# A change to a kernel

A Trainium2 kernel in raw Bass. Each change is traced through the code before it is run; then its result is given, and at the end why.

## The inputs

From the reference program:

~~~python
D_MODEL = 1024
BATCH = 1
SEQ = 512
DEPTH = 2
EPS_RMS = 1e-6
EPS_LN = 1e-5
W_CONV = D_MODEL
CONV_K = 31
W_POOL = D_MODEL
POOL_WINDOWS = (2, 4, 8, 16)
POOL_GROUPS = len(POOL_WINDOWS)
POOL_GW = W_POOL // POOL_GROUPS
W_EVEN_IN = 3 * W_CONV + 2 * W_POOL
W_EVEN_MIX = W_CONV + W_POOL
LRU_HEADS = 12
LRU_HD = 128
W_LRU = LRU_HEADS * LRU_HD
LRU_CONV_K = 4
LRU_C = 8.0
N_EVEN = (DEPTH + 1) // 2
N_ODD = DEPTH // 2
N_A_LAYERS = DEPTH // 2
N_B_LAYERS = DEPTH - N_A_LAYERS
SSM_GROUP = 16
SSM_GROUPS = D_MODEL // SSM_GROUP
SSM_STATE = 64
SSM_CHUNK = 128
DT_MIN = 1e-3
DT_MAX = 1e-1
HEAD_DIM = 64
N_HEADS = D_MODEL // HEAD_DIM
N_KV_HEADS = N_HEADS // 4
GQA_GROUP = N_HEADS // N_KV_HEADS
WINDOW = 128
ATTN_BLOCK = 128
ROPE_THETA = 500000.0
ROT_DIM = HEAD_DIM // 4
D_FF = 4 * D_MODEL
PLE_DIM = 256
RMS_EPS = 1e-6
NEG_INF = -1e30
_drawn_inputs = setup_inputs
def setup_inputs(seed=0):
    out = dict(first_inputs(seed))
    for name, value in second_inputs(seed + 1).items():
        if name != "x":
            out[name + "_2"] = value
    return out
def setup_inputs(seed=0):
    import zlib
    import numpy as np
    out = dict(_drawn_inputs(seed))
    spreads = {}
    factors = {'norm_even': 4.147,
     'conv_a_b': 8.0,
     'ln_a_g': 8.0,
     'ln_a_b': 8.0,
     'pool_b': 8.0,
     'norm_odd': 6.184,
     'b_rg': 8.0,
     'b_ig': 8.0,
     'norm_mix_2': 6.611,
     'ssm_lambda_re_2': 64.0,
     'ssm_log_dt_2': 2.714,
     'ssm_b_re_2': 3.684,
     'ssm_b_im_2': 3.704,
     'ssm_c_re_2': 3.753,
     'ssm_c_im_2': 3.718,
     'kv_norm_2': 8.0,
     'attn_sinks_2': 24.665,
     'norm_ple_2': 8.0,
     'norm_final_2': 7.99}
    for name, (base, spread) in spreads.items():
        noise = np.random.default_rng([zlib.crc32(name.encode()), seed]).standard_normal(out[name].shape)
        drawn = base * np.exp(spread * noise) if base else spread * noise
        out[name] = __import__('jax').numpy.asarray(drawn.astype(out[name].dtype))
    for name, factor in factors.items():
        out[name] = (out[name] * factor).astype(out[name].dtype)
    return out
~~~

## The kernel

This version passes the check below. Parts that the changes do not touch are left out, as marked.

~~~python
import math
from contextlib import ExitStack
import numpy as np
import concourse.bass as bass
from concourse import mybir
F32 = mybir.dt.float32
F32R = mybir.dt.float32r
ALU = mybir.AluOpType
ACT = mybir.ActivationFunctionType
AX = mybir.AxisListType
T = 512
NC8 = 8
PI = math.pi
TWO_PI_HI = 6.28125
TWO_PI_MID = float(np.float32(2 * PI - 6.28125))
TWO_PI_LO = float(np.float32(2 * PI - 6.28125 - TWO_PI_MID))
ROUND = 12582912.0
VECS = [
    ("norm_even", 8), ("conv_a_w", 31 * 8), ("conv_a_b", 8), ("ln_a_g", 8), ("ln_a_b", 8),
    ("pool_b", 8), ("pool_scale", 8), ("norm_odd", 8), ("conv_c_w", 4 * 12), ("conv_c_b", 12),
    ("b_rg", 12), ("b_ig", 12), ("lru_lambda", 12), ("final_norm", 8), ("norm_mix", 16),
    ("ssm_d", 8), ("kv_norm", 8), ("norm_mlp", 16), ("norm_ple", 16), ("norm_final", 8),
    ("sinks", 16),
]
VCOL = {}
_at = 0
for _n, _c in VECS:
    VCOL[_n] = _at
    _at += _c
# ... lines 30 to 37 stand in the diff
    def stage(self, name):
        self.sem, self.n = self.k.semaphore(f"{self.name}_{name}"), 0
    def wait(self, *tokens):
        for t in tokens:
            if isinstance(t, (list, tuple)) and not (len(t) == 2 and isinstance(t[1], int)):
                self.wait(*t)
                continue
            if t is None:
                continue
            sem, value = t
            if self.seen.get(sem, 0) < value:
                self.seen[sem] = value
                self.items.append(("wait", sem, value))
    def __call__(self, fn, *tokens, quiet=False):
        self.wait(*tokens)
        if quiet:
            self.items.append(("op", fn, None, 0))
            return None
        self.n += 1
        self.items.append(("op", fn, self.sem, 1))
        return (self.sem, self.n)
    @property
    def last(self):
# ... lines 61 to 63 left out
        self.ap, self.free = ap, []
class Ring:
    def __init__(self, aps):
        self.slots = [Slot(a) for a in aps]
    def take(self):
        return self.slots.pop(0)
    def give(self, s, *tokens):
        s.free = list(tokens)
        self.slots.append(s)
# ... lines 73 to 75 left out
        self.free = []
        self.ready = {}
class Builder:
# ... lines 79 to 95 left out
    def load(self, dst, src, *tokens, sem):
        self.sp.wait(*tokens)
# ... lines 98 to 101 left out
        self.sp.items.append(("op", lambda e: e.dma_start(dst, src), sem, 16))
        return (sem, self.dma_n[sem])
    def fence(self):
        return [e.last for e in self.engines if e.last]
    def weights_init(self, raw, hi, lo, dram):
# ... lines 107 to 109 left out
        for _ in range(self.NR):
# ... lines 111 to 119 left out
    def _split(self):
# ... lines 121 to 127 left out
        self.hi_tok[i] = self.act(lambda e: e.activation(hi, raw, ACT.Copy), self.raw_tok[i], done)
        self.lo_tok[i] = self.pool(
            lambda e: e.tensor_tensor(lo, raw, hi.bitcast(F32), ALU.subtract), self.hi_tok[i], done)
        self._dma()
    def weights(self, what):
        i = len(self.used)
        self.used.append(what)
        if self.dry:
            self.order.append(what)
# ... lines 137 to 147 left out
    def mm3(self, out, wh, wl, xh, xl, start, stop, *tokens, last=False):
        self.pe.wait(*tokens)
        self.pe(lambda e: e.matmul(out, wh, xh, start=start, stop=False), quiet=True)
        self.pe(lambda e: e.matmul(out, wl, xh, start=False, stop=False), quiet=True)
        return self.pe(lambda e: e.matmul(out, wh, xl, start=False, stop=stop), quiet=not last)
    def linear(self, what, x, chunks, bank, wait_x=True):
# ... lines 154 to 156 left out
        self.pe.wait(bank.free, self.hi_tok[i], self.lo_tok[i])
        for n, c in enumerate(chunks):
            ws = slice(n * 128, n * 128 + 128)
            tok = self.mm3(bank.ap[:, :], wh[:, ws], wl[:, ws], x.hi[:, c, :], x.lo[:, c, :],
                           n == 0, n == len(chunks) - 1, x.ready[c], last=n == len(chunks) - 1)
        self.unit_done(i, tok)
        return tok
    def emit(self, block):
        def run(q, sems):
            def go(eng):
                for it in q.items:
                    if it[0] == "wait":
                        eng.wait_ge(sems[it[1]], it[2])
# ... lines 170 to 179 left out
def program(nc, ctx, k, D, stop=None):
    pe, act, dve, pool = k.pe, k.act, k.dve, k.pool
    def sb(name, shape, dt=F32, c=ctx):
        return c.enter_context(nc.sbuf_tensor(name, shape, dt))
    H = sb("H", [128, 8, T])
# ... lines 185 to 188 left out
    CO = sb("CO", [128, NCC])
# ... lines 190 to 198 left out
    BK = Ring(banks)
    TR = Ring([TMP[:, i, :] for i in range(NT)])
    ident = CO[:, 0:128]
    def vec(name, c):
        return VE[:, VCOL[name] + c:VCOL[name] + c + 1]
    k.stage("init")
    t_ve = k.load(VE[:, :], D["vecs"], sem="d_ve")
    t_h = [k.load(H[:, c, :], D["xT"][c], sem=f"d_h{c}") for c in range(8)]
# ... lines 207 to 210 left out
    H_tok = list(t_h)
    H_rd = [[] for _ in range(8)]
    pe.wait(t_ones, t_co)
    act.wait(t_ve)
    dve.wait(t_ve, t_co)
# ... lines 216 to 231 left out
    def stat_a(eps):
        b = BK.take()
        pe.wait(sumsq.tok, b.free)
# ... lines 235 to 241 left out
    def stat_b(tok):
        b = BK.take()
        pe.wait(tok, b.free)
        for j in range(4):
            t = pe(lambda e, j=j: e.matmul(b.ap[:, j * 128:j * 128 + 128], SM[:, 8 + j:9 + j].to_broadcast([128, 128]),
                                           ident, start=True, stop=True), quiet=j < 3)
# ... lines 248 to 258 left out
        dst.ready[c] = [a, d]
# ... lines 260 to 264 left out
        dst.ready[c] = [a, d]
# ... lines 266 to 268 left out
        for dst, name, off in outs:
# ... lines 270 to 272 left out
        H_tok[c] = dve(lambda e: e.tensor_tensor(H[:, c, :], H[:, c, :], src, ALU.add), toks, H_tok[c], H_rd[c])
        return H_tok[c]
    def bg(n):
        for _ in range(n):
# ... lines 277 to 296 left out
    def gate(b, t, lag, s, ts, dst, c):
        g, sg = TR.take(), TR.take()
# ... lines 299 to 306 left out
    def done(name):
        if stop != name:
            return False
        for c in range(8):
            k.load(D["out"][c], H[:, c, :], H_tok[c], sem="d_out")
        k.sp.wait(("d_out", k.dma_n["d_out"]))
        return True
    k.stage("even")
    scope = ExitStack()
# ... lines 316 to 339 left out
    for c in range(8):
# ... lines 341 to 343 left out
        def glu(rs, rt, b=bg_, t=t_g, st=st):
# ... lines 345 to 349 left out
        bv = BK.take()
        t_v = k.linear(("in_even", 0, c), P0, range(8), bv)
        def val(rs, rt, b=bv, t=t_v, st=st, c=c):
            s = st["s"]
            v = TR.take()
            d = scale_psum(v.ap[:, 0:T], b, rs, rt, t, v.free)
# ... lines 356 to 365 left out
    def windows(c, v, tv):
        g = c // 2
        w = 2 << g
        cur, tok = v, tv
# ... lines 370 to 380 left out
        d = dve(lambda e, cur=cur: e.scalar_tensor_tensor(v.ap[:, 0:T], cur.ap[:, 0:T], 1.0 / w, v.ap[:, 0:T],
                                                          ALU.mult, ALU.subtract), a, tok, tv)
        TR.give(cur, d)
        return d
    for h in range(2):
        for c in range(4 * h, 4 * h + 4):
# ... lines 387 to 389 left out
            d = scale_psum(v.ap[:, 0:T], b, lag.rs, lag.rt, t, v.free)
# ... lines 391 to 396 left out
        pe.wait(k.hi_tok[i], k.lo_tok[i])
        yb = {}
        for g in range(2):
            for n in range(2):
                b = BK.take()
                pe.wait(b.free)
                for kc in range(2):
                    o = ((g * 2 + kc) * 2 + n) * 128
                    c = (h * 2 + g) * 2 + kc
                    t = k.mm3(b.ap[:, :], wh[:, o:o + 128], wl[:, o:o + 128], P2.hi[:, c, :], P2.lo[:, c, :],
                              kc == 0, kc == 1, P2.ready[c], last=kc == 1)
                c = (h * 2 + g) * 2 + n
                s = TR.take()
                a = act(lambda e, b=b, c=c, s=s: e.activation(
                    s.ap[:, 0:T], b.ap[:, :], ACT.Identity, bias=PBS[:, c:c + 1], scale=vec("pool_scale", c)),
# ... lines 412 to 423 left out
    P2.free = [t_d]
    def out_pass(what, src, base, final, outs=(), x0=0):
        for n in range(8):
            b = BK.take()
            t = k.linear((what, base, n), src, range(x0, x0 + 8), b)
# ... lines 429 to 432 left out
        src.free = [t]
# ... lines 434 to 443 left out
    a = act(lambda e, b=b: e.activation(mu.ap[:, 0:T], b.ap[:, :], ACT.Copy, scale=1.0 / 1024), t, mu.free)
    BK.give(b, a)
    cs = []
    for c in range(8):
        d = dve(lambda e, c=c: e.tensor_tensor(CV[:, c, :], CV[:, c, :], mu.ap[:, 0:T], ALU.subtract), a, t1, cv_tok[c])
        cs.append(d)
# ... lines 450 to 453 left out
    for c in range(8):
        d = dve(lambda e, c=c: e.tensor_tensor(CV[:, c, :], CV[:, c, :], ln_rs, ALU.mult), ln_t, cs[c], sumsq.tok)
        s = TR.take()
        a = act(lambda e, c=c, s=s: e.activation(s.ap[:, 0:T], CV[:, c, :], ACT.Sigmoid, bias=vec("ln_a_b", c),
                                                 scale=vec("ln_a_g", c)), d, s.free)
        a2 = dve(lambda e, c=c: e.tensor_scalar(CV[:, c, :], CV[:, c, :], vec("ln_a_g", c), vec("ln_a_b", c),
# ... lines 460 to 462 left out
        ln.append(d)
    rs_free[ln_i] = [ln[-1]]
    for c in range(8):
        b = BK.take()
        t = k.linear(("in_even", 0, 16 + c), P0, range(8), b)
        gate(b, t, lag, Slot(CV[:, c, :]), ln[c], P2, c)
    P0.free = [t]
    lag.end([dve.last])
    P2.free = []
    out_pass("out_even", P2, 0, True, [(P0, "norm_odd", 0)])
    fence = k.fence()
    scope.close()
    if done("even"):
        return
# ... lines 477 to 485 stand in the diff
    Yh = sb("Yh", [128, 12, T], F32R, scope)
    Yl = sb("Yl", [128, 12, T], F32R, scope)
    Y = Split(Yh, Yl)
    Y.free = fence
    XP = sb("XP", [128, 3, 3 + T], F32, scope)
    GT = sb("GT", [128, 9, T], F32, scope)
    GR = Ring([GT[:, i, :] for i in range(9)])
# ... lines 493 to 498 stand in the diff
    a = act(lambda e: e.activation(SP4[:, 0, :], lam, ACT.Abs), fence)
    a = act(lambda e: e.activation(SP4[:, 0, :], SP4[:, 0, :], ACT.Exp, scale=-1.0), a)
    a = act(lambda e: e.activation(SP4[:, 0, :], SP4[:, 0, :], ACT.Ln, bias=1.0), a)
    d = dve(lambda e: e.tensor_scalar(SP4[:, 1, :], lam, -1.0, 0.0, ALU.mult, ALU.max), fence)
    d = dve(lambda e: e.tensor_tensor(SP4[:, 0, :], SP4[:, 0, :], SP4[:, 1, :], ALU.add), a, d)
    t_sp4 = dve(lambda e: e.tensor_scalar(SP4[:, 0, :], SP4[:, 0, :], 4.0, None, ALU.mult), d)
    ch = {"t": [t_sp] + fence, "m": None}
    def small(eng, fn):
        def go():
            ch["t"] = eng(fn, ch["t"])
        k.bg.append(go)
    def sw(i):
        return SW[:, i, :]
    def spc(n):
        return SPT[:, SC[n]:SC[n] + 32]
    small(act, lambda e: e.activation(sw(0), spc("ldt"), ACT.Exp))
    small(dve, lambda e: e.tensor_tensor(sw(1), spc("lre"), sw(0), ALU.mult))
    small(act, lambda e: e.activation(sw(1), sw(1), ACT.Exp))
    small(dve, lambda e: e.tensor_tensor(sw(2), spc("lim"), sw(0), ALU.mult))
    for which, quarter in ((3, 0.0), (4, 0.25)):
        small(dve, lambda e, q=quarter: e.tensor_scalar(sw(5), sw(2), 1.0 / (2 * PI), q, ALU.mult, ALU.add))
        small(dve, lambda e: e.tensor_scalar(sw(5), sw(5), ROUND, None, ALU.add))
        small(dve, lambda e: e.tensor_scalar(sw(5), sw(5), ROUND, None, ALU.subtract))
        small(dve, lambda e: e.scalar_tensor_tensor(sw(6), sw(5), -TWO_PI_HI, sw(2), ALU.mult, ALU.add))
        small(dve, lambda e: e.scalar_tensor_tensor(sw(6), sw(5), -TWO_PI_MID, sw(6), ALU.mult, ALU.add))
        small(dve, lambda e: e.scalar_tensor_tensor(sw(6), sw(5), -TWO_PI_LO, sw(6), ALU.mult, ALU.add))
        small(dve, lambda e, q=quarter: e.tensor_scalar(sw(6), sw(6), 2 * PI * q, PI, ALU.add, ALU.min))
        small(dve, lambda e: e.tensor_scalar(sw(6), sw(6), -PI, None, ALU.max))
        small(act, lambda e, w=which: e.activation(sw(w), sw(6), ACT.Sin))
    small(dve, lambda e: e.memset(PW[:, 0, 0, :], 1.0))
    small(dve, lambda e: e.memset(PW[:, 1, 0, :], 0.0))
    small(dve, lambda e: e.tensor_tensor(PW[:, 0, 1, :], sw(1), sw(4), ALU.mult))
    small(dve, lambda e: e.tensor_tensor(PW[:, 1, 1, :], sw(1), sw(3), ALU.mult))
    def small_cmul(o, x, y, t):
        for i, (p, q) in enumerate(((0, 0), (1, 1), (0, 1), (1, 0))):
# ... lines 534 to 550 stand in the diff
    small(dve, lambda e: e.tensor_tensor(sw(0), sw(0), sw(1), ALU.add))
    small(dve, lambda e: e.reciprocal(sw(0), sw(0)))
    small(dve, lambda e: e.tensor_scalar(sw(1), PW[:, 0, 1, :], 1.0, None, ALU.subtract))
    small(dve, lambda e: e.tensor_tensor(sw(2), sw(1), lre, ALU.mult))
    small(dve, lambda e: e.tensor_tensor(sw(3), PW[:, 1, 1, :], lim, ALU.mult))
    small(dve, lambda e: e.tensor_tensor(sw(4), PW[:, 1, 1, :], lre, ALU.mult))
    small(dve, lambda e: e.tensor_tensor(sw(5), sw(1), lim, ALU.mult))
    small(dve, lambda e: e.tensor_tensor(sw(2), sw(2), sw(3), ALU.add))
    small(dve, lambda e: e.tensor_tensor(sw(4), sw(4), sw(5), ALU.subtract))
    small(dve, lambda e: e.tensor_tensor(sw(2), sw(2), sw(0), ALU.mult))
    small(dve, lambda e: e.tensor_tensor(sw(4), sw(4), sw(0), ALU.mult))
    def v3(ap):
        return ap.rearrange("p (g h) -> p g h", h=16)
    def coef(i):
        return SW[:, i, :].unsqueeze(2).to_broadcast([128, 32, 16])
    br_, bi_ = (v3(SPT[:, SC[n]:SC[n] + 512]) for n in ("br", "bi"))
    def bbar():
        s = [TR.take() for _ in range(2)]
        w = ch["t"]
        for r, (x, y, op) in enumerate(((br_, bi_, ALU.subtract), (bi_, br_, ALU.add))):
            u0 = v3(s[0].ap[:, 0:512])
            u1 = v3(s[1].ap[:, 0:512])
            a = dve(lambda e, u0=u0, x=x: e.tensor_tensor(u0, coef(2), x, ALU.mult), w, s[0].free)
            b = dve(lambda e, u1=u1, y=y: e.tensor_tensor(u1, coef(4), y, ALU.mult), w, s[1].free)
            w = dve(lambda e, u0=u0, u1=u1, r=r, op=op: e.tensor_tensor(BB[:, r, :, :], u0, u1, op), a, b)
        TR.give(s[0], w)
        TR.give(s[1], w)
# ... lines 578 to 584 stand in the diff
        b = BK.take()
        t = k.linear(("in_odd", 0, h), P0, range(8), b)
        def evac(rs, rt):
            x = XR.take()
            d = scale_psum(x.ap[:, 3:], b, rs, rt, t, x.free, t_xp)
            BK.give(b, d)
            s = TR.take()
            w = [VE[:, VCOL["conv_c_w"] + 4 * h + j:VCOL["conv_c_w"] + 4 * h + j + 1] for j in range(4)]
            a = act(lambda e: e.activation(s.ap[:, 0:T], x.ap[:, 0:T], ACT.Identity, bias=vec("conv_c_b", h), scale=w[0]),
                    d, s.free)
            for j in range(1, 4):
                a = dve(lambda e, j=j: e.scalar_tensor_tensor(s.ap[:, 0:T], x.ap[:, j:j + T], w[j], s.ap[:, 0:T],
                                                             ALU.mult, ALU.add), a)
# ... lines 598 to 600 left out
    def rgig(g):
        i = k.weights(("rgig", 0, g))
        wh, wl = k.tiles(i)
        pe.wait(k.hi_tok[i], k.lo_tok[i])
        tt = []
        for h in range(4 * g, 4 * g + 4):
            o = (h % 4) * 256
            bs = []
            for r in range(2):
                b = BK.take()
                pe.wait(b.free)
                ws = slice(o + 128 * r, o + 128 * r + 128)
                bs.append((b, k.mm3(b.ap[:, :], wh[:, ws], wl[:, ws], Y.hi[:, h, :], Y.lo[:, h, :],
                                    True, True, Y.ready[h], last=True)))
# ... lines 615 to 617 left out
            a = act(lambda e, t=t, b=b0, h=h: e.activation(t.ap, b.ap[:, :], ACT.Sigmoid, bias=vec("b_rg", h)), p0, t.free)
            BK.give(b0, a)
            a2 = act(lambda e, x=ix, b=b1, h=h: e.activation(x.ap, b.ap[:, :], ACT.Sigmoid, bias=vec("b_ig", h)), p1, ix.free)
            BK.give(b1, a2)
            a = act(lambda e, t=t, h=h: e.activation(t.ap, t.ap, ACT.Tanh, scale=SP4[:, 0, h:h + 1]), a, t_sp4)
            xc, tx, ts = xcs[h]
            m = pool(lambda e, x=ix, xc=xc: e.tensor_tensor(x.ap, x.ap, xc.ap[:, 0:T], ALU.mult), a2, tx)
            TR.give(xc, m, *ts)
            tt.append((h, t, a, ix, m))
# ... lines 627 to 642 left out
    def gates(g):
        for h in range(4 * g, 4 * g + 4):
# ... lines 645 to 647 left out
            Y.free = [k.pe_tok.get(rg_unit[g])]
# ... lines 649 to 663 left out
    P0.free = [t]
    lag.end([dve.last])
    for n in range(8):
# ... lines 667 to 669 left out
        if n % 2 == 1:
            i = k.weights(("out_odd4", 0, n // 2))
            wh, wl = k.tiles(i)
            pe.wait(k.hi_tok[i], k.lo_tok[i])
            for m in range(2):
                b = BK.take()
                pe.wait(b.free)
                for kc in range(4):
                    ws = slice((4 * m + kc) * 128, (4 * m + kc) * 128 + 128)
                    t = k.mm3(b.ap[:, :], wh[:, ws], wl[:, ws], Y.hi[:, 8 + kc, :], Y.lo[:, 8 + kc, :],
                              kc == 0, kc == 3, Y.ready[8 + kc], last=kc == 3)
                c = n - 1 + m
                BK.give(b, add_to_h(c, b.ap[:, :], t))
                H_rd[c] = [sumsq(H[:, c, :], c, H_tok[c], c == 0)]
            k.unit_done(i, t)
    fence = k.fence()
    scope.close()
    if done("odd"):
        psc.close()
# ... lines 689 to 700 stand in the diff
    for c in range(8):
        H_tok[c] = dve(lambda e, c=c, rs=rs: e.scalar_tensor_tensor(H[:, c, :], H[:, c, :], vec("final_norm", c), rs,
                                                            ALU.mult, ALU.mult), rt, H_tok[c], H_rd[c])
        H_rd[c] = [sumsq(H[:, c, :], c, H_tok[c], c == 0)]
    rs_free[ri] = [H_tok[7]]
    if done("fnorm"):
        sub.close()
        scope.close()
        psc.close()
        return
    px_free = [[], []]
    mt_free = [[], []]
    px_tok = {}
# ... lines 714 to 880 stand in the diff
        TR.give(y, a)
        TR.give(g1, *split(G, q, g1.ap[:, 0:T], a))
    fence = k.fence()
    sub.close()
    scope.close()
    psc.close()
    if done("ssmx"):
        return
    scope = ExitStack()
    P1 = Split(sb("P1hb", [128, 8, T], F32R, scope), sb("P1lb", [128, 8, T], F32R, scope))
    P2 = Split(sb("P2hb", [128, 8, T], F32R, scope), sb("P2lb", [128, 8, T], F32R, scope))
    P1.free = P2.free = fence
# ... lines 893 to 904 left out
    P0.free = [t]
    if done("mix0"):
        scope.close()
        return
    def mlp(l, src, ha, hb, dst):
        bufs = [ha, hb]
        lag = Lag()
        def up(qt):
            dstq = bufs[qt % 2]
            for c in range(8):
                b = BK.take()
                t = k.linear((f"up{l}", 0, 8 * qt + c), src, range(8), b)
                def evac(rs, rt, b=b, t=t, c=c):
                    s = TR.take()
                    d = dve(lambda e: e.scalar_tensor_tensor(s.ap[:, 0:T], b.ap[:, :], 0.0, rs, ALU.max, ALU.mult),
                            t, rt, s.free)
                    BK.give(b, d)
                    a = act(lambda e: e.activation(dstq.hi[:, c, :], s.ap[:, 0:T], ACT.Square), d, dstq.free)
                    a2 = act(lambda e: e.activation(s.ap[:, 0:T], s.ap[:, 0:T], ACT.Square), a)
                    x = dve(lambda e: e.tensor_tensor(dstq.lo[:, c, :], s.ap[:, 0:T], dstq.hi[:, c, :].bitcast(F32),
                                                      ALU.subtract), a2, dstq.free)
# ... lines 926 to 929 left out
        def down(qt):
            x = bufs[qt % 2]
            for n in range(8):
# ... lines 933 to 935 left out
                if qt == 3:
                    norm_in(n, [(dst, "norm_ple", 8 * l)])
# ... lines 938 to 943 left out
        src.free = [up(3)]
        lag.end([dve.last])
        down(2)
        down(3)
    def proj(l, PJ, PT):
# ... lines 949 to 952 left out
        toks = []
        for h in range(2):
            i = k.weights((f"proj{l}", 0, h))
            wh, wl = k.tiles(i)
            pe.wait(k.hi_tok[i], k.lo_tok[i])
            for n in range(4):
                b = BK.take()
                pe.wait(b.free)
                for kc in range(2):
                    ws = slice((n * 2 + kc) * 128, (n * 2 + kc) * 128 + 128)
                    t = k.mm3(b.ap[:, :], wh[:, ws], wl[:, ws], PT.hi[:, kc, :], PT.lo[:, kc, :],
                              kc == 0, kc == 1, PT.ready[kc], last=kc == 1)
                toks.append(act(lambda e, b=b, c=4 * h + n: e.activation(PJ[:, c, :], b.ap[:, :], ACT.Copy), t, PT.free))
                BK.give(b, toks[-1])
            k.unit_done(i, t)
        return toks
    def ple(l, src, PJ, tp, outs):
        lag = Lag()
        for n in range(8):
            b = BK.take()
            t = k.linear((f"gate{l}", 0, n), src, range(8), b)
            def evac(rs, rt, b=b, t=t, n=n):
                s = TR.take()
                d = scale_psum(s.ap[:, 0:T], b, rs, rt, t, s.free)
# ... lines 977 to 982 left out
        src.free = [t]
        lag.end([dve.last])
    PJ = sb("PJ", [128, 8, T], F32, scope)
    PT = Split(sb("PTh", [128, 2, T], F32R, scope), sb("PTl", [128, 2, T], F32R, scope))
    PT.free = fence
    tp = proj(0, PJ, PT)
    mlp(0, P1, P0, P2, P1)
    if done("mlp0"):
        scope.close()
        return
    ple(0, P1, PJ, tp, [(P0, "norm_mix", 8), (P2, "kv_norm", 0)])
    if done("ple0"):
        scope.close()
        return
    fence = k.fence()
    scope.close()
    k.stage("att")
    scope = ExitStack()
    P1 = Split(sb("P1hc", [128, 8, T], F32R, scope), sb("P1lc", [128, 8, T], F32R, scope))
    P2b = Split(sb("P2hc", [128, 8, T], F32R, scope), sb("P2lc", [128, 8, T], F32R, scope))
    P1.free = fence
    at = ExitStack()
# ... lines 1005 to 1010 left out
    t_ro = k.load(RO[:, :, :], D["rope"], fence, sem="d_ro")
# ... lines 1012 to 1036 left out
    def ropes(keep):
        while len(pend) > keep:
            dst, s, d, key = pend.pop(0)
# ... lines 1040 to 1044 left out
    for hf in range(2):
        i = k.weights(("wv", 0, hf))
        wh, wl = k.tiles(i)
        pe.wait(k.hi_tok[i], k.lo_tok[i], [b.free for b in vb])
        for tb in range(4):
            for kc in range(4):
# ... lines 1051 to 1055 left out
                pe.wait(P2.ready[c])
                pe(lambda e, o=o, xh=xh, w=wh[:, ws], c=c: e.matmul(o, xh, w, start=c == 0, stop=False), quiet=True)
                pe(lambda e, o=o, xh=xh, w=wl[:, ws]: e.matmul(o, xh, w, start=False, stop=False), quiet=True)
                t = pe(lambda e, o=o, xl=xl, w=wh[:, ws], c=c: e.matmul(o, xl, w, start=False, stop=c == 7),
                       quiet=kc != 3)
# ... lines 1061 to 1070 left out
    P0.free = [t]
# ... lines 1072 to 1075 left out
    def scores(n):
        blk, kv = n // 4, n % 4
        k0, nk = (128, 128) if blk == 0 else (0, 256)
        p_ = slice(64 * (kv % 2), 64 * (kv % 2) + 64)
# ... lines 1080 to 1082 left out
        for hp in range(2):
            b = BK.take()
            pe.wait(b.free, rope_tok["k", kv // 2])
# ... lines 1086 to 1091 left out
            bv = b.ap[:, :].rearrange("p (a k) -> p a k", a=2)[:, :, 0:nk]
# ... lines 1093 to 1115 left out
    def attend(n, out, w):
# ... lines 1117 to 1119 left out
        for hf in halves:
            b = BK.take()
            pe.wait(b.free)
# ... lines 1123 to 1130 left out
        for s, _ in out:
            TR.give(s, t)
        b = BK.take()
        pe.wait(b.free)
        p_ = slice(64 * (kv % 2), 64 * (kv % 2) + 64)
# ... lines 1136 to 1139 left out
        for s, _, _ in wt:
            TR.give(s, t)
        cs = slice(4 * (kv // 2), 4 * (kv // 2) + 4)
        ts = slice(128 * blk, 128 * blk + 128)
        bv = b.ap[p_, :].rearrange("p (c t) -> p c t", c=4)
# ... lines 1145 to 1159 left out
    acc_free[0] = [dve.last, act.last]
    fence = k.fence()
    at.close()
    PJ = sb("PJb", [128, 8, T], F32, scope)
    PT = Split(sb("PThb", [128, 2, T], F32R, scope), sb("PTlb", [128, 2, T], F32R, scope))
    PT.free = fence
    P2b.free = fence
# ... lines 1167 to 1171 left out
    P1.free = [t]
    if done("mix1"):
        scope.close()
# ... lines 1175 to 1177 left out
    if done("mlp1"):
        scope.close()
        return
    ple(1, P0, PJ, tp, [])
    rs, rt, ri = stat_b(stat_a(1e-6))
    for c in range(8):
        s = TR.take()
        d = dve(lambda e, c=c, s=s, rs=rs: e.scalar_tensor_tensor(s.ap[:, 0:T], H[:, c, :], vec("norm_final", c), rs,
                                                          ALU.mult, ALU.mult), rt, H_tok[c], s.free)
        o = k.load(D["out"][c], s.ap[:, 0:T], d, sem="d_out")
    k.sp.wait(o)
    scope.close()
def matrices(x):
    heads = [(0, 4), (1, 5), (2, 6), (3, 7), (8, 12), (9, 13), (10, 14), (11, 15)]
    cols = np.concatenate([np.arange(64) + 64 * h for pair in heads for h in pair])
    rg = np.concatenate([x["w_rg"][0], x["w_ig"][0]])
# ... lines 1194 to 1214 left out
def pack(order, mats):
    out = np.empty((len(order), 128, 8, 128), np.float32)
    for i, what in enumerate(order):
# ... lines 1218 to 1228 left out
        else:
            for j, (r, c) in enumerate(unit_tiles(what)):
                out[i, :, j, :] = m[r * 128:r * 128 + 128, c * 128:c * 128 + 128]
    return out.reshape(len(order), 128, 1024)
def vectors(x):
    cols = []
    def add(v, n):
        cols.append(np.asarray(v).reshape(n, 128).T)
    add(x["norm_even"][0], 8)
    cols.append(x["conv_a_w"][0].reshape(31, 8, 128).transpose(2, 1, 0).reshape(128, 248))
    for n in ("conv_a_b", "ln_a_g", "ln_a_b", "pool_b", "pool_scale", "norm_odd"):
        add(x[n][0], 8)
    cols.append(x["conv_c_w"][0].reshape(4, 12, 128).transpose(2, 1, 0).reshape(128, 48))
# ... lines 1242 to 1245 left out
    add(x["ssm_d_2"][0], 8)
# ... lines 1247 to 1250 left out
    cols.append(np.repeat(x["attn_sinks_2"][0][None, :], 128, axis=0))
    return np.ascontiguousarray(np.concatenate(cols, axis=1))
def constants():
    c = np.zeros((128, NCC), np.float32)
    c[:, 0:128] = np.eye(128, dtype=np.float32)
# ... lines 1256 to 1259 left out
    i = np.arange(128)[:, None]
    j = np.arange(256)[None, :]
    ok = (j <= i + 128) & (i + 128 - j < 128)
    c[:, CC["mask"]:CC["mask"] + 256] = np.where(ok, 0.0, -1e30)
    for g in range(4):
        w = 2 << g
        c[:, CC["cnt"] + 16 * g:CC["cnt"] + 16 * g + 16] = w / np.minimum(np.arange(1, 17), w)
    return c
def rope_tables():
    inv = np.float32(500000.0) ** (-np.arange(0, 16, 2, dtype=np.float32) / np.float32(16))
    ang = np.arange(T, dtype=np.float32)[None, :] * inv[:, None].astype(np.float32)
    r = np.zeros((128, 2, T), np.float32)
    r[:, 0, :] = 1.0
    for base in (0, 8, 64, 72):
        r[base:base + 8, 0, :] = np.cos(ang)
        r[base:base + 8, 1, :] = np.sin(ang)
    return r
def ssm_parameters(x):
    def gn(a):
        return a.reshape(32, 2, 64).transpose(1, 2, 0).reshape(128, 32)
    ldt = np.repeat(x["ssm_log_dt_2"][0][:, None], 64, axis=1)
# ... lines 1281 to 1287 stand in the diff
    with ExitStack() as ctx:
        k = Builder(nc, ctx, order)
        program(nc, ctx, k, D, stop)
        if order is not None:
            with nc.Block() as block:
                k.emit(block)
    return k.used
def layout(x, order):
    t = lambda a: np.ascontiguousarray(a)
    return {
        "w": pack(order, matrices(x)),
        "xT": t(x["x"][0].T.reshape(8, 128, T)),
        "pT": t(x["p_2"][:, 0].transpose(0, 2, 1).reshape(2, 2, 128, T).transpose(0, 2, 1, 3)),
# ... lines 1301 to 1305 left out
SHAPES = {"w": (1, 128, 1024), "xT": (8, 128, T), "pT": (2, 128, 2, T), "vecs": (128, NV), "consts": (128, NCC),
          "rope": (128, 2, T), "ssm": (128, NSC)}
def kernel(**inputs):
# ... lines 1309 to 1311 left out
    x = {n: np.asarray(a) for n, a in inputs.items()}
# ... lines 1313 to 1316 left out
    out = r.results[0]["out_0"].reshape(1024, T)
    return np.ascontiguousarray(out.T).reshape(1, T, 1024)
~~~

## The check

Each version is built for the chip and then run in the instruction-level simulator with its race detector on. The run must end, and the outputs must be finite and agree with the reference within bounds. A version can fail by a data race, a semaphore race, a deadlock, NaN or inf, wrong values, a read of memory that it has not written, or a refusal by the build. The simulator fills memory that was never written with NaN and refuses most reads of bytes that still belong to an earlier tile.

## Change 1, to the kernel above

~~~diff
--- before.py
+++ after.py
@@ -30,8 +30,8 @@
 NV = _at
 CC = {"ident": 0, "rot": 128, "mask": 256, "cnt": 512, "sgn": 576}
 NCC = 580
-SC = {"lre": 0, "lim": 32, "ldt": 64, "br": 96, "bi": 608, "cr": 1120, "ci": 1632}
-NSC = 2144
+SC = {"lre": 0, "lim": 32, "ldt": 64, "br": 96, "bi": 608, "cr": 1120, "ci": 1632, "d4": 2144}
+NSC = 2176
 class Engine:
     def __init__(self, k, name):
         self.k, self.name, self.items, self.seen, self.sem, self.n = k, name, [], {}, None, 0
@@ -477,9 +477,9 @@
     k.stage("odd")
     psc = ExitStack()
     SPT = sb("SPT", [128, NSC], F32, psc)
-    PW = sb("PW", [128, 2, 9, 32], F32, psc)
+    PW = sb("PW", [128, 2, 5, 32], F32, psc)
     BB = sb("BB", [128, 2, 32, 16], F32, psc)
-    A8 = sb("A8", [128, 2, 2, 32], F32, psc)
+    A4 = sb("A4", [128, 2, 2, 32], F32, psc)
     SW = sb("SW", [128, 12, 32], F32, psc)
     SP4 = sb("SP4", [128, 2, 12], F32, psc)
     scope = ExitStack()
@@ -493,6 +493,7 @@
     XR = Ring([XP[:, i, :] for i in range(3)])
     for s in GR.slots + XR.slots:
         s.free = fence
+    D4 = SPT[:, SC["d4"]:SC["d4"] + 32]
     t_xp = pool(lambda e: e.memset(XP[:, :, 0:3], 0.0), fence)
     t_sp = k.load(SPT[:, :], D["ssm"], fence, sem="d_sp")
     lam = VE[:, VCOL["lru_lambda"]:VCOL["lru_lambda"] + 12]
@@ -534,17 +535,10 @@
             small(dve, lambda e, i=i, p=p, q=q: e.tensor_tensor(t[i], x[p], y[q], ALU.mult))
         small(dve, lambda e: e.tensor_tensor(o[0], t[0], t[1], ALU.subtract))
         small(dve, lambda e: e.tensor_tensor(o[1], t[2], t[3], ALU.add))
-    tmp4 = SW[:, 0:12, :]
-    for n in (1, 2, 4):
-        x = [PW[:, r, 1:1 + n, :] for r in range(2)]
-        y = [PW[:, r, n:n + 1, :].to_broadcast([128, n, 32]) for r in range(2)]
-        o = [PW[:, r, n + 1:2 * n + 1, :] for r in range(2)]
-        if n < 4:
-            t4 = [SW[:, 4 + 2 * i:4 + 2 * i + n, :] for i in range(4)]
-        else:
-            t4 = [BB[:, 0, 4 * 2 * i:4 * 2 * i + 8, :].rearrange("p a b -> p (a b)").rearrange("p (m g) -> p m g", m=4)
-                  for i in range(4)]
-        small_cmul(o, x, y, t4)
+    for n in (1, 2):
+        small_cmul([PW[:, r, n + 1:2 * n + 1, :] for r in range(2)], [PW[:, r, 1:1 + n, :] for r in range(2)],
+                   [PW[:, r, n:n + 1, :].to_broadcast([128, n, 32]) for r in range(2)],
+                   [SW[:, 4 + 2 * i:4 + 2 * i + n, :] for i in range(4)])
     lre, lim = spc("lre"), spc("lim")
     small(dve, lambda e: e.tensor_tensor(sw(0), lre, lre, ALU.mult))
     small(dve, lambda e: e.tensor_tensor(sw(1), lim, lim, ALU.mult))
@@ -578,7 +572,7 @@
         ch["t"] = w
     k.bg.append(bbar)
     for i, (r, sg) in enumerate(((0, 1.0), (0, 1.0), (1, -1.0), (1, 1.0))):
-        small(dve, lambda e, i=i, r=r, sg=sg: e.tensor_scalar(A8[:, i // 2, i % 2, :], PW[:, r, 8, :], sg, None, ALU.mult))
+        small(dve, lambda e, i=i, r=r, sg=sg: e.tensor_scalar(A4[:, i // 2, i % 2, :], PW[:, r, 4, :], sg, None, ALU.mult))
     lag = Lag()
     xcs, heads = {}, {}
     def xr_unit(h):
@@ -689,12 +683,13 @@
         return
     k.stage("ssm")
     scope = ExitStack()
-    U = sb("U", [128, 8, T], F32, scope)
-    SS = sb("SS", [128, 65, 2, 32], F32, scope)
+    U4 = sb("U4", [128, 32, 128], F32, scope)
+    SS = sb("SS", [128, 129, 2, 32], F32, scope)
     BX = sb("BX", [128, 2, 32, 32], F32, scope)
     sub = ExitStack()
-    PX = sb("PX", [128, 2, 2, 8, 128], F32, sub)
-    MT = sb("MT", [128, 2, 2, 8, 128], F32, sub)
+    U = sb("U", [128, 2, T], F32, sub)
+    PX = sb("PX", [128, 2, 2, 4, 128], F32, sub)
+    MT = sb("MT", [128, 2, 2, 4, 128], F32, sub)
     t_px = pool(lambda e: e.memset(PX[:, :, :, :, :], 0.0), fence)
     t_ss = pool(lambda e: e.memset(SS[:, 0, :, :], 0.0), fence)
     rs, rt, ri = stat_b(stat_a(1e-6))
@@ -714,167 +709,180 @@
     def in_tables(q):
         z = q % 2
         t = [TR.take() for _ in range(4)]
-        tv = [s.ap[:, 0:512].rearrange("p (j g h) -> p j g h", j=8, g=4) for s in t]
+        tv = [s.ap[:, 0:256].rearrange("p (g j h) -> p g j h", g=4, j=4) for s in t]
         def pw(r):
-            return PW[:, r, 7::-1, 4 * q:4 * q + 4].unsqueeze(3).to_broadcast([128, 8, 4, 16])
+            return PW[:, r, 3::-1, 4 * q:4 * q + 4].rearrange("p m g -> p g m").unsqueeze(3).to_broadcast([128, 4, 4, 16])
         def b_(r):
-            return BB[:, r, 4 * q:4 * q + 4, :].unsqueeze(1).to_broadcast([128, 8, 4, 16])
+            return BB[:, r, 4 * q:4 * q + 4, :].unsqueeze(2).to_broadcast([128, 4, 4, 16])
         tk = []
         for i, (x, y) in enumerate(((0, 0), (1, 1), (0, 1), (1, 0))):
-            eng = pool if i % 2 else dve
-            tk.append(eng(lambda e, i=i, x=x, y=y: e.tensor_tensor(tv[i], pw(x), b_(y), ALU.mult), t[i].free, ch["t"]))
+            tk.append(pool(lambda e, i=i, x=x, y=y: e.tensor_tensor(tv[i], pw(x), b_(y), ALU.mult), t[i].free, ch["t"]))
         out = []
         for r, op in ((0, ALU.subtract), (1, ALU.add)):
             for par in range(2):
                 ps = slice(64 * par, 64 * par + 64)
-                o = PX[ps, z, r, :, :].rearrange("p j (g w h) -> p j g w h", g=4, w=2)[:, :, :, par, :]
+                o = PX[ps, z, r, :, :].rearrange("p g (j w h) -> p g j w h", j=4, w=2)[:, :, :, par, :]
                 out.append(dve(lambda e, r=r, op=op, ps=ps, o=o: e.tensor_tensor(o, tv[2 * r][ps], tv[2 * r + 1][ps], op),
                                tk[2 * r], tk[2 * r + 1], px_free[z], t_px))
         for s in t:
             TR.give(s, out[-1])
-        px_tok[q] = [out[1], out[3]]
+        px_tok[q] = out
     def transposes(q):
         z = q % 2
         toks = []
-        last = None
         for r in range(2):
-            for hf in range(2):
-                b = BK.take()
-                pe.wait(b.free, px_tok[q])
-                for j in range(4):
-                    last = pe(lambda e, b=b, r=r, j=j, hf=hf: e.transpose(
-                        b.ap[:, j * 128:j * 128 + 128], PX[:, z, r, 4 * hf + j, :], ident), quiet=j < 3)
-                a = act(lambda e, b=b, r=r, hf=hf: e.activation(
-                    MT[:, z, r, 4 * hf:4 * hf + 4, :].rearrange("p a b -> p (a b)"), b.ap[:, :], ACT.Copy), last, mt_free[z])
-                BK.give(b, a)
-                toks.append(a)
-        a = act(lambda e: e.activation(BX[:, :, 4 * q:4 * q + 4, :].rearrange("p r g h -> p r (g h)"),
-                                       PX[:, z, :, 7, :], ACT.Copy), px_tok[q])
-        px_free[z] = [last, a]
+            b = BK.take()
+            pe.wait(b.free, px_tok[q])
+            for g in range(4):
+                last = pe(lambda e, b=b, r=r, g=g: e.transpose(b.ap[:, g * 128:g * 128 + 128], PX[:, z, r, g, :], ident),
+                          quiet=g < 3)
+            a = act(lambda e, b=b, r=r: e.activation(MT[:, z, r, :, :].rearrange("p a b -> p (a b)"), b.ap[:, :],
+                                                     ACT.Copy), last, mt_free[z])
+            BK.give(b, a)
+            toks.append(a)
+        a = [pool(lambda e, r=r: e.tensor_copy(BX[:, r, 4 * q:4 * q + 4, :], PX[:, z, r, :, 96:128]), px_tok[q], fence)
+             for r in range(2)]
+        px_free[z] = [last, *a]
         return toks, a
     in_tables(0)
+    in_tables(1)
     rs, rt, ri = stat_b(stat_a(1e-6))
-    in_tables(1)
     u_tok = []
+    u4_tok = {}
     for c in range(8):
-        u_tok.append(dve(lambda e, c=c, rs=rs: e.scalar_tensor_tensor(U[:, c, :], H[:, c, :], vec("norm_mix", c), rs,
-                                                              ALU.mult, ALU.mult), rt, H_tok[c]))
+        u_tok.append(dve(lambda e, c=c, rs=rs: e.scalar_tensor_tensor(
+            U[:, c % 2, :], H[:, c, :], vec("norm_mix", c), rs, ALU.mult, ALU.mult),
+            rt, H_tok[c], u4_tok.get(c - 2), fence))
         H_rd[c] = H_rd[c] + [u_tok[c]]
+        if c % 2 == 1:
+            ts = []
+            for j in range(4):
+                for pr in range(4):
+                    src = U[32 * pr:32 * pr + 32, :, j::4]
+                    dst = U4[32 * j:32 * j + 32, 4 * (c - 1) + pr:4 * (c + 1):4, :]
+                    if (4 * j + pr) % 3 == 2:
+                        ts.append(act(lambda e, d=dst, s=src: e.activation(d, s, ACT.Copy), u_tok[c - 1:c + 1], fence))
+                    else:
+                        ts.append(dve(lambda e, d=dst, s=src: e.tensor_copy(d, s), u_tok[c - 1:c + 1], fence))
+            u4_tok[c - 1] = u4_tok[c] = ts
     rs_free[ri] = [u_tok[7]]
+    bx_tok = []
     v_tok = []
-    bx_tok = []
-    SSv = SS[:, :, :, :].rearrange("p c r x -> p r c x")
     for q in range(8):
         z = q % 2
         mt, a = transposes(q)
         bx_tok.append(a)
-        for pr in range(4):
+        for hp in range(2):
             b = BK.take()
-            pe.wait(b.free, mt, u_tok[q])
-            p_ = slice(32 * pr, 32 * pr + 32)
-            for r in range(2):
-                for j in range(8):
-                    t = pe(lambda e, b=b, r=r, j=j, p_=p_: e.matmul(
-                        b.ap[:, 64 * r:64 * r + 64], MT[p_, z, r, j, :], U[p_, q, j::8], start=j == 0, stop=j == 7),
-                        quiet=not (r == 1 and j == 7)) if False else pe(
-                        (lambda b, r, j, p_, z, q: lambda e: e.matmul(
-                            b.ap[:, 64 * r:64 * r + 64], MT[p_, z, r, j, :], U[p_, q, j::8], start=j == 0, stop=j == 7))(b, r, j, p_, z, q),
-                        quiet=not (r == 1 and j == 7))
-            a = act((lambda b, x: lambda e: e.activation(SSv[:, :, 1:65, x], b.ap[:, 0:128].rearrange("p (r c) -> p r c", r=2),
-                                                        ACT.Copy))(b, 4 * q + pr), t, fence)
+            pe.wait(b.free, mt, u4_tok[q])
+            for x in range(2):
+                g = 2 * hp + x
+                for r in range(2):
+                    t = pe(lambda e, b=b, r=r, x=x, g=g, z=z, q=q: e.matmul(
+                        b.ap[:, 256 * x + 128 * r:256 * x + 128 * r + 128], MT[:, z, r, g, :], U4[:, 4 * q + g, :],
+                        start=True, stop=True), quiet=not (x == 1 and r == 1))
+            o = SS[:, 1:129, :, 4 * q + 2 * hp:4 * q + 2 * hp + 2].rearrange("p c r x -> p x r c")
+            a = act(lambda e, b=b, o=o: e.activation(o, b.ap[:, :].rearrange("p (x r c) -> p x r c", x=2, r=2), ACT.Copy),
+                    t, fence)
             BK.give(b, a)
         v_tok.append(a)
         mt_free[z] = [t]
         if q + 2 < 8:
             in_tables(q + 2)
+    fence2 = [pe.last, act.last, dve.last, pool.last]
+    sub.close()
+    sub = ExitStack()
+    CA = sb("CA", [128, 2, 2, 4, 5, 32], F32, sub)
+    TT = sb("TT", [128, 2, 4, 128], F32, sub)
+    t_ca = pool(lambda e: e.memset(CA[:, :, :, :, :, :], 0.0), fence2)
+    t_tt = pool(lambda e: e.memset(TT[:, :, :, :], 0.0), fence2)
+    cr_, ci_ = (v3(SPT[:, SC[n]:SC[n] + 512]) for n in ("cr", "ci"))
+    ca_free = [[], []]
+    ca_tok, tt_tok = {}, {}
+    def out_tables(q):
+        z = q % 2
+        t = [TR.take() for _ in range(4)]
+        tv = [s.ap[:, 0:320].rearrange("p (g m h) -> p g m h", g=4, m=5) for s in t]
+        def pw(r):
+            return PW[:, r, :, 4 * q:4 * q + 4].rearrange("p m g -> p g m").unsqueeze(3).to_broadcast([128, 4, 5, 16])
+        def c_(x):
+            return x[:, 4 * q:4 * q + 4, :].unsqueeze(2).to_broadcast([128, 4, 5, 16])
+        tk = []
+        for i, (x, y) in enumerate(((cr_, 0), (ci_, 1), (cr_, 1), (ci_, 0))):
+            tk.append(pool(lambda e, o=tv[i], x=c_(x), y=pw(y): e.tensor_tensor(o, x, y, ALU.mult), t[i].free, ch["t"]))
+        n = dve(lambda e, x=t[2].ap[:, 0:320]: e.tensor_scalar(x, x, -1.0, None, ALU.mult), tk[2])
+        out = []
+        for r in range(2):
+            for par in range(2):
+                ps = slice(64 * par, 64 * par + 64)
+                out.append(dve(lambda e, ps=ps, o=CA[ps, z, r, :, :, 16 * par:16 * par + 16], x=tv[2 * r], y=tv[2 * r + 1]:
+                               e.tensor_tensor(o, x[ps], y[ps], ALU.subtract), tk, n, ca_free[z], t_ca))
+        for s in t:
+            TR.give(s, out[-1])
+        ca_tok[q] = out
+    def toeplitz(q):
+        z = q % 2
+        b = BK.take()
+        pe.wait(b.free, ca_tok[q], bx_tok)
+        for g in range(4):
+            for r in range(2):
+                t = pe(lambda e, b=b, g=g, r=r: e.matmul(
+                    b.ap[0:32, 128 * g:128 * g + 128], BX[:, r, 4 * q + g, :],
+                    CA[:, z, r, g, 0:4, :].rearrange("p m h -> p (m h)"), start=r == 0, stop=r == 1),
+                    quiet=not (g == 3 and r == 1))
+        bv = b.ap[0:32, :].rearrange("p (g n) -> p g n", g=4)
+        ts = [act(lambda e, j=j: e.activation(TT[32 * j:32 * j + 32, z, :, 32 * j:128], bv[:, :, 0:128 - 32 * j],
+                                              ACT.Copy), t, ca_free[z], t_tt) for j in range(4)]
+        BK.give(b, ts[-1])
+        for g in range(4):
+            d4 = D4[:, 4 * q + g:4 * q + g + 1]
+            ts.append(dve(lambda e, g=g, d4=d4: e.scalar_tensor_tensor(TT[:, z, g, :], ident, d4, TT[:, z, g, :],
+                                                                      ALU.mult, ALU.add), ts[:4]))
+        tt_tok[q] = ts[4:]
+    out_tables(0)
+    toeplitz(0)
+    out_tables(1)
+    toeplitz(1)
     tS = [v_tok[-1], t_ss]
     SC4 = TR.take()
     s1, s2 = SC4.ap[:, 0:64].rearrange("p (r x) -> p r x", r=2), SC4.ap[:, 64:128].rearrange("p (r x) -> p r x", r=2)
     w = SC4.free
-    for c in range(2, 64):
-        a = dve(lambda e, c=c: e.tensor_tensor(s1, SS[:, c - 1, :, :], A8[:, 0, :, :], ALU.mult), tS, w)
-        b = dve(lambda e, c=c: e.tensor_tensor(s2, SS[:, c - 1, ::-1, :], A8[:, 1, :, :], ALU.mult), tS, w)
+    for c in range(2, 128):
+        a = dve(lambda e, c=c: e.tensor_tensor(s1, SS[:, c - 1, :, :], A4[:, 0, :, :], ALU.mult), tS, w)
+        b = dve(lambda e, c=c: e.tensor_tensor(s2, SS[:, c - 1, ::-1, :], A4[:, 1, :, :], ALU.mult), tS, w)
         a = dve(lambda e, c=c: e.tensor_tensor(s1, s1, SS[:, c, :, :], ALU.add), a)
         tS = dve(lambda e, c=c: e.tensor_tensor(SS[:, c, :, :], s1, s2, ALU.add), a, b)
         w = tS
     TR.give(SC4, tS)
-    fence2 = [pe.last, act.last, dve.last, pool.last]
-    sub.close()
-    sub = ExitStack()
-    CA = sb("CA", [128, 2, 2, 4, 9, 32], F32, sub)
-    BD = sb("BD", [128, 2, 8, 128], F32, sub)
-    t_ca = pool(lambda e: e.memset(CA[:, :, :, :, :, :], 0.0), fence2)
-    t_bd = pool(lambda e: e.memset(BD[:, :, :, :], 0.0), fence2)
-    cr_, ci_ = (v3(SPT[:, SC[n]:SC[n] + 512]) for n in ("cr", "ci"))
-    ca_free = [[], []]
-    bd_free = [[], []]
     G = P0
     for q in range(8):
         z = q % 2
-        t = [TR.take() for _ in range(4)]
-        tv = [s.ap[:, 0:576].rearrange("p (g m h) -> p g m h", g=4, m=9) for s in t]
-        def pw(r, q=q):
-            return PW[:, r, :, 4 * q:4 * q + 4].rearrange("p m g -> p g m").unsqueeze(3).to_broadcast([128, 4, 9, 16])
-        def c_(x, q=q):
-            return x[:, 4 * q:4 * q + 4, :].unsqueeze(2).to_broadcast([128, 4, 9, 16])
-        tk = []
-        for i, (x, y) in enumerate(((cr_, 0), (ci_, 1), (cr_, 1), (ci_, 0))):
-            eng = pool if i % 2 else dve
-            tk.append(eng(lambda e, o=tv[i], x=c_(x), y=pw(y): e.tensor_tensor(o, x, y, ALU.mult), t[i].free, ch["t"]))
-        out = []
-        for par in range(2):
-            ps = slice(64 * par, 64 * par + 64)
-            o = CA[ps, z, 0, :, :, 16 * par:16 * par + 16]
-            out.append(dve(lambda e, ps=ps, o=o, x=tv[0], y=tv[1]: e.tensor_tensor(o, x[ps], y[ps], ALU.subtract),
-                           tk[0], tk[1], ca_free[z], t_ca))
-            o = CA[ps, z, 1, :, :, 16 * par:16 * par + 16]
-            n = dve(lambda e, ps=ps, x=tv[2]: e.tensor_scalar(x[ps], x[ps], -1.0, None, ALU.mult), tk[2])
-            out.append(dve(lambda e, ps=ps, o=o, x=tv[2], y=tv[3]: e.tensor_tensor(o, x[ps], y[ps], ALU.subtract),
-                           n, tk[3], ca_free[z], t_ca))
-        for s in t:
-            TR.give(s, out[-1])
         b = BK.take()
-        pe.wait(b.free, out, bx_tok)
-        for pr in range(4):
+        pe.wait(b.free, tS, tt_tok[q], u4_tok[q])
+        for g in range(4):
+            o = b.ap[:, 128 * g:128 * g + 128]
+            pe(lambda e, o=o, z=z, g=g, q=q: e.matmul(o, TT[:, z, g, :], U4[:, 4 * q + g, :], start=True, stop=False),
+               quiet=True)
             for r in range(2):
-                t_k = pe((lambda b, pr, r, z, q: lambda e: e.matmul(
-                    b.ap[32 * pr:32 * pr + 32, 0:256], BX[:, r, 4 * q + pr, :],
-                    CA[:, z, r, pr, 0:8, :].rearrange("p m h -> p (m h)"), start=r == 0, stop=r == 1))(b, pr, r, z, q),
-                    quiet=not (pr == 3 and r == 1))
-        bd = []
-        for pr in range(4):
-            p_ = slice(32 * pr, 32 * pr + 32)
-            bd.append(act((lambda b, p_, z: lambda e: e.activation(
-                BD[p_, z, :, p_], b.ap[p_, 0:256].rearrange("p (m h) -> p m h", m=8), ACT.Copy))(b, p_, z),
-                t_k, bd_free[z], t_bd))
-        BK.give(b, bd[-1])
-        b = BK.take()
-        pe.wait(b.free, u_tok[q], tS)
-        for pr in range(4):
-            pass
-        pe.wait(bd)
-        bv = b.ap[:, :].rearrange("p (i c) -> p i c", i=8)
-        uv = U[:, q, :].rearrange("p (c i) -> p i c", i=8)
-        for tau in range(8):
-            pe(lambda e, bv=bv, uv=uv, z=z, tau=tau: e.matmul(bv[:, tau:8, :], BD[:, z, tau, :], uv[:, 0:8 - tau, :],
-                                                             start=tau == 0, stop=False, skip_group_check=True), quiet=True)
-        for pr in range(4):
-            p_ = slice(32 * pr, 32 * pr + 32)
-            for i in range(8):
-                for r in range(2):
-                    t_y = pe((lambda bv, p_, i, r, pr, z, q: lambda e: e.matmul(
-                        bv[p_, i, :], CA[:, z, r, pr, 1 + i, :], SS[:, 0:64, r, 4 * q + pr], start=False,
-                        stop=r == 1 and i == 7, skip_group_check=True))(bv, p_, i, r, pr, z, q),
-                        quiet=not (pr == 3 and i == 7 and r == 1))
-        ca_free[z] = [t_y]
-        bd_free[z] = [t_y]
+                t = pe(lambda e, o=o, z=z, g=g, q=q, r=r: e.matmul(
+                    o, CA[:, z, r, g, 1:5, :].rearrange("p m h -> p (m h)"), SS[:, 0:128, r, 4 * q + g],
+                    start=False, stop=r == 1), quiet=not (g == 3 and r == 1))
+        ca_free[z] = [t]
+        if q + 2 < 8:
+            out_tables(q + 2)
+            toeplitz(q + 2)
         y, g1 = TR.take(), TR.take()
-        yv = y.ap[:, 0:T].rearrange("p (c i) -> p i c", i=8)
-        d = dve(lambda e, yv=yv, uv=uv, bv=bv, q=q: e.scalar_tensor_tensor(yv, uv, vec("ssm_d", q), bv, ALU.mult, ALU.add),
-                t_y, y.free)
-        BK.give(b, d)
-        a = act(lambda e, y=y, g=g1: e.activation(g.ap[:, 0:T], y.ap[:, 0:T], ACT.Square), d, g1.free)
-        a = dve(lambda e, g=g1: e.tensor_scalar(g.ap[:, 0:T], g.ap[:, 0:T], 0.044715, 1.0, ALU.mult, ALU.add), a)
+        yt = []
+        for i in range(4):
+            for pr in range(4):
+                o, x = y.ap[32 * pr:32 * pr + 32, i:T:4], b.ap[32 * i:32 * i + 32, 128 * pr:128 * pr + 128]
+                if pr % 2:
+                    yt.append(act(lambda e, o=o, x=x: e.activation(o, x, ACT.Copy), t, y.free))
+                else:
+                    yt.append(dve(lambda e, o=o, x=x: e.tensor_copy(o, x), t, y.free))
+        BK.give(b, yt)
+        a = act(lambda e, y=y, g=g1: e.activation(g.ap[:, 0:T], y.ap[:, 0:T], ACT.Square), yt, g1.free)
+        a = dve(lambda e, y=y, g=g1: e.tensor_scalar(g.ap[:, 0:T], g.ap[:, 0:T], 0.044715, 1.0, ALU.mult, ALU.add), a)
         a = dve(lambda e, y=y, g=g1: e.tensor_tensor(g.ap[:, 0:T], g.ap[:, 0:T], y.ap[:, 0:T], ALU.mult), a)
         a = act(lambda e, g=g1: e.activation(g.ap[:, 0:T], g.ap[:, 0:T], ACT.Sigmoid, scale=2 * math.sqrt(2 / PI)), a)
         a = dve(lambda e, y=y, g=g1: e.tensor_tensor(g.ap[:, 0:T], g.ap[:, 0:T], y.ap[:, 0:T], ALU.mult), a)
@@ -1281,7 +1289,8 @@
     b = [x[n][0].reshape(32, 2, 64, 16).transpose(1, 2, 0, 3).reshape(128, 512) for n in ("ssm_b_re_2", "ssm_b_im_2")]
     c = [x[n][0].reshape(32, 2, 16, 64).transpose(1, 3, 0, 2).reshape(128, 512) for n in ("ssm_c_re_2", "ssm_c_im_2")]
     return np.ascontiguousarray(np.concatenate(
-        [gn(x["ssm_lambda_re_2"][0]), gn(x["ssm_lambda_im_2"][0]), gn(ldt)] + b + c, axis=1))
+        [gn(x["ssm_lambda_re_2"][0]), gn(x["ssm_lambda_im_2"][0]), gn(ldt)] + b + c
+        + [np.tile(x["ssm_d_2"][0].reshape(32, 32).T, (4, 1))], axis=1))
 def build(nc, order, arrays, stop=None):
     D = {n: nc.dram_tensor(f"in_{n}", a, F32, kind="ExternalInput").ap() for n, a in arrays.items()}
     D["out"] = nc.dram_tensor("out_0", (8, 128, T), F32, kind="ExternalOutput").ap()
~~~

### Trace

1. The hunks, in order.
- `SC` gains `d4` at 2144, and `NSC` becomes 2176.
- `PW` shrinks from 9 to 5 powers, and `A8` becomes `A4`.
- `D4` is a view of `SPT`.
- The power loop runs over n = 1, 2. `A4` takes power 4.
- Stage ssm gets `U4`, a longer `SS` (129), a two-slot `U`, and smaller `PX` and `MT`.
- `in_tables`, `transposes`, the `U` to `U4` shuffle and the V matmuls are rewritten.
- `CA` and `TT` replace `CA` and `BD`, with the functions `out_tables` and `toeplitz`. The scan runs to 127.
- The output loop now writes one bank per q, and 16 copies unpack it into `y`.
- `ssm_parameters` appends the tiled D.

2. Parameter width: 3·32 + 4·512 = 2144, plus 32 gives 2176 = `NSC`, and `SHAPES` uses `NSC`. The appended array is a 32x32 transpose tiled 4 times, so it is 128x32. Row 32j+wh, column 4q+g holds D of channel 32(4q+g)+wh, as `D4[:, 4q+g]` needs. The load `t_sp` starts the `ch["t"]` chain, which precedes every table.

3. Powers. n=1 writes PW[2] from PW[1]·PW[1]. n=2 writes PW[3:5] from PW[1:3]·PW[2]. Scratch reaches `SW[:, 10:12]` of 12. Slots 0 and 1 come from the memsets and the first products, so all five are written. `PW[:, r, 3::-1]` gives powers 3,2,1,0, and `A4` reads index 4. This closes in bounds.

4. Space per partition. The `ssm` scope now holds U4 16384 + SS 33024 + BX 8192 + U 4096 + PX 8192 + MT 8192 = 78080 B, against 73984 before. `psc` is 16224 against 17120, so this stage's peak rises by 3200 B. The odd scope is close by: 16224+49152+6180+18432 = 89988, against 94304 now. The permanent total depends on omitted lines, so no refusal can be derived.

5. Is `U` overwritten too early? c=0 and 1 write slots 0 and 1. At c=1, 16 copies wait on `u_tok[0:2]` and are stored as `u4_tok[0]` and `u4_tok[1]`. c=2 waits `u4_tok.get(0)`, c=3 waits `u4_tok.get(1)`, and c=7 waits `u4_tok[5]`. For c=1 the destination groups are pr and 4+pr. For c=7 they are 24+pr and 28+pr, which fills 32 groups. Shapes are [32,2,128] on both sides, and each copy has a single input, so changing quadrant is fine.

6. V path. `PX` column 32j+16w+h holds power 3-j for w=par, and the rest is zero from `t_px`. The transpose puts (j,w,h) on partitions, matching `U4`. A bank takes columns 256x+128r, the last ending at 512. Each matmul is a closed group with `start=True, stop=True`. The Trainium skill (PSUM page) states that `first_mm` clears bits, not data, so earlier columns survive. ACT writes SS[1:129], and `SS[:, 0]` comes from `t_ss`.

7. Reuse of `PX` and `MT`: `px_free[z] = [last, *a]` covers the last transpose and both Pool copies. `mt_free[z] = [t]` is the last V matmul, and ACT waits it. Is the nested list `a` in `bx_tok` misread as a token? Its second element is a tuple, not an int, so `wait` recurses. `u_tok[c-1:c+1]` behaves likewise.

8. Second `sub`. `fence2` takes the last token of all four compute engines. Both memsets wait it, and the writers wait `t_ca` and `t_tt`. CA 10240 + TT 4096 fits in the released 20480 B.

9. `out_tables`: four Pool products of 320 elements, then the DVE negation on `tk[2]`, then subtractions on `tk, n, ca_free[z], t_ca`. The released slots carry `out[-1]`, the last DVE reader. Slots were already used to 576 elements. Both inputs of each subtraction start at the same partition.

10. `toeplitz`: K=128, M=32, 128 columns per g, and each pair r=0,1 finishes before the next starts. ACT puts K(i-j) at row block j, column block i. Lower blocks stay zero from `t_tt`, and the DVE diagonal adds `ident`·`d4`. For q+2, ACT waits `ca_free[z]`, set to the last matmul of q, which also follows the `TT` reads on PE. It waits all `bx_tok`. Deadlock does not arise either, since every wait points to an item emitted earlier.

11. Scan: c=2 reads SS[1] and adds SS[2]. c=127 reads SS[126]. The output matmul uses SS[0:128], so chunk c gets its entering state, with powers 1 to 4 from `1:5`. Operand widths are 128 and 128. The values hold.

12. Output copies: `o, x = y.ap[32 * pr:32 * pr + 32, i:T:4], b.ap[32 * i:32 * i + 32, 128 * pr:128 * pr + 128]`. For i=0, pr=0 DVE reads bank b, partitions 0-31, columns 0-127. For pr=1 ACT reads the same bank and partitions, columns 128-255. i=2 uses partitions 64-95 and i=3 uses 96-127, again on both engines. The `y` mapping is right and the destinations are disjoint.

13. Does anything order those reads? Odd pr gives `act(..., t, y.free)` and even pr gives `dve(..., t, y.free)`. Both engines wait the same PE token `t` and old `y` releases, and no ACT copy waits a DVE copy or the reverse. Each engine has eight reads of the bank, starting from the same `t`. DVE runs i=0..3 with pr 0,2, and ACT runs i=0..3 with pr 1,3, so both walk the quadrants in the same order. The skill's PSUM page states that two engines on one bank and quadrant raise `PSUM_COLLISION`, reads against reads and disjoint columns included. No line closes this.

14. The release side is sound: `BK.give(b, yt)` holds all 16 tokens, and Square waits `yt`. The conflict lies between the readers only. Elsewhere the new code gives each bank one reader: ACT for MT, SS and TT.

15. Ranking: arithmetic, bounds, lifetimes and waits close on the printed lines. The unordered ACT and DVE reads of one bank and quadrant appear in every q, first at q=0. The forecast is a PSUM bank conflict there. The doubt is whether the detector counts a pair of reads; if it does not, the version should pass.

Verdict before the run: it fails with a data race (chance of passing: 43 in 100).

### Result

The version failed with a data race.

~~~text
PsumBankConflict: PSUM bank conflict (core 0): DVE READ(B6) and the earlier Activation READ(B6) both use PSUM bank 6, partitions 0-31, and nothing orders them: the earlier instruction is Activation instruction #402 and engine DVE is only synchronized with Activation instructions through #400.
Prior Instruction I-9475 : ACT Activation out=[dt.float32@TMP_set+501696:[[5184, 32], [4, 128]]] in=[dt.float32@B6_set+384:[[512, 32], [1, 128]], 0, 1, 0] func=ActivationFunctionType.Copy  update:S[act_ssm]++1
Current Instruction I-13553 : DVE TensorCopy out=[dt.float32@TMP_set+4032:[[5184, 32], [4, 128]]] in=[dt.float32@B6_set:[[512, 32], [1, 128]]]  update:S[dve_ssm]++1
~~~

## Trying a fix

Step 13 found this: the message's ACT read is the i=0, pr=3 copy (B6 column 384), its DVE read i=0, pr=0 (column 0), both on partitions 0-31. DVE is synchronized only through #400, the ACT read is #402. One engine must read the bank.

~~~diff
--- before.py
+++ after.py
@@ -877,8 +877,5 @@
             for pr in range(4):
                 o, x = y.ap[32 * pr:32 * pr + 32, i:T:4], b.ap[32 * i:32 * i + 32, 128 * pr:128 * pr + 128]
-                if pr % 2:
-                    yt.append(act(lambda e, o=o, x=x: e.activation(o, x, ACT.Copy), t, y.free))
-                else:
-                    yt.append(dve(lambda e, o=o, x=x: e.tensor_copy(o, x), t, y.free))
+                yt.append(dve(lambda e, o=o, x=x: e.tensor_copy(o, x), t, y.free))
         BK.give(b, yt)
         a = act(lambda e, y=y, g=g1: e.activation(g.ap[:, 0:T], y.ap[:, 0:T], ACT.Square), yt, g1.free)
~~~

All 16 unpacking copies now stand in DVE's queue, so no ACT read meets them on the bank; `t` orders them after the matmuls and `yt` still holds the bank's release and Square. No space, slot or value changes. The remaining risk is a fault in the later output loop or the layers after it, which the stopped run never reached. The trace's arithmetic and waits close there, so a pass is likely. Chance of passing: 90 in 100.

The patched version passed the check.

The pass bears out the cause, and the rest of the output loop and the later layers hold too; the patched version was not run on a chip. The patch cures the fault: VectorE alone now reads the bank in each q. It gives up the sharing of the 16 copies with ScalarE. "One engine must read the bank" is too strong, since a wait between the two engines' reads would also order them.

## Why change 1 failed

The deciding rule is on the PSUM page of the Trainium skill: two engines may not use one bank and 32-partition quadrant at once, even for two reads of disjoint columns. Before the change a single DVE `scalar_tensor_tensor` read the whole bank through `bv`, so no second reader existed.

A chip would be exposed too. The same page reports that on trn2 overlapping ScalarE and VectorE reads of one bank and quadrant ended with status 1004 and mostly wrong data. This kernel was not run on a chip.

The trace in hindsight. Step 13 decided it, with step 12 supplying the map: `pr` moves columns and `i` moves partitions. Both steps hold. The byte sums of steps 4 and 8 recount to 78080, 73984, 94304, 89988 and 20480. Step 4 left the permanent total open because it rested on left-out lines; the built and simulated program settles that doubt. The doubt in step 15, whether a pair of reads counts, is settled by the failing run, which names two reads. That the pair came from q=0 is not shown by the message. The pass of the patched version agrees with steps 5 to 11, which found the other waits, bounds and values of the change sound.

To carry over. When the accesses to one PSUM bank, reads or writes, are divided between two engines without a wait between them, work out which index moves the partitions and check that the split never leaves both engines in one 32-partition quadrant; disjoint columns do not help.
